# A change to a kernel

A Trainium2 kernel in Tile. Each change is traced through the code before it is run; then its result is given, and at the end why.

## The reference

~~~python
import numpy as np
def setup_inputs():
    return {
        "x": np.random.randn(8192, 8192).astype(np.float32),
    }
def reference(x: np.ndarray) -> np.ndarray:
    return np.std(x, axis=1)
import numpy as _np_drawn
_drawn = setup_inputs
def setup_inputs():
    _np_drawn.random.seed(6380020)
    return _drawn()
~~~

## The kernel

This version passes the check below.

~~~python
from contextlib import ExitStack
import concourse.bass as bass
import concourse.tile as tile
from concourse import bass_utils, mybir
from concourse._compat import with_exitstack
FP32 = mybir.dt.float32
ACTF = mybir.ActivationFunctionType
ALU = mybir.AluOpType
@with_exitstack
def kernel_body(
    ctx: ExitStack,
    tc: tile.TileContext,
    x: bass.AP,
    out: bass.AP,
):
    ctx.enter_context(tc.tile_critical(sync_engine=mybir.EngineType.Pool))
    nc = tc.nc
    P = nc.NUM_PARTITIONS
    R, C = x.shape
    N = float(C)
    F = nc.vector.BN_STATS_FMAX
    SD = nc.vector.BN_STATS_DIM
    AX = mybir.AxisListType.X
    TR = 4
    E = 16
    G = (R // P - TR) // 2
    GA = (R // P - E) // 2
    B0 = 2 * (G - 1)
    T0 = 2 * GA * P
    xg = x[0:T0, :].rearrange("(g p j) m -> g p (j m)", g=GA, p=P, j=2)
    xe = x[T0:R, :].rearrange("(p e) m -> p (e m)", p=P)
    xg = [xg[g] for g in range(GA)] + [xe[:, 2 * k * C:2 * (k + 1) * C] for k in range(G - GA)]
    xt_rows = [xe[:, (E - TR + t) * C:(E - TR + t + 1) * C] for t in range(TR)]
    out_g = out[0:T0].rearrange("(g q) -> g q", q=2 * P)
    out_e = out[T0:R].rearrange("(p e) -> p e", p=P)
    ACT_ROW = 3072
    N_D = float(C - ACT_ROW)
    H = C // 2
    pieces = [(3072, 768), (1536, 1024), (1024, 0), (1024, 512), (512, 0), (512, 0), (256, 0), (256, 0)]
    def sb(name, shape, dt=FP32):
        return ctx.enter_context(nc.sbuf_tensor(name, shape, dt))[:]
    def sem(name):
        return ctx.enter_context(nc.semaphore(name))
    NBUF = 3
    buf = [sb(f"x{i}", [P, 2 * C]) for i in range(NBUF)]
    dump = sb("dump", [P, C], mybir.dt.uint8)
    s_all = sb("s_all", [P, 2 * G + TR])
    q_all = sb("q_all", [P, 2 * G + TR])
    half = sb("half", [P, 2])
    agg = sb("agg", [P, 2 * G + TR - 1 - B0, 2])
    ident = sb("ident", [P, P])
    cinv = sb("cinv", [P, 1])
    nd = sb("nd", [P, 1])
    vN = sb("vN", [P, 2 * G])
    m2 = sb("m2", [P, 2 * G])
    u, w, uq, wq = (sb(n, [P, TR]) for n in ("u", "w", "uq", "wq"))
    t3 = sb("t3", [P, TR - 1])
    warm = sb("warm", [P, 1])
    fin = sb("fin", [P, 2])
    std_e = sb("std_e", [P, E])
    std_g = sb("std_g", [GA, P, 2])
    n_act = sum(1 for _, a in pieces if a)
    n_bn = sum(-(-(n - a) // F) for n, a in pieces)
    tri = sb("tri", [P, 3 * n_act + n_bn * SD])
    q_p = sb("q_p", [P, n_act])
    m_p = sb("m_p", [P, n_act])
    bns = [sb(f"bn{i}", [P, (C - ACT_ROW) // F * SD]) for i in range(2)]
    ps_g = ctx.enter_context(nc.psum_tensor("ps_g", [GA, 2, P], FP32))[:]
    class Line:
        def __init__(self, eng, name):
            self.eng, self.sem, self.n = eng, sem(name), 0
        def did(self, ins):
            ins.then_inc(self.sem, 1)
            self.n += 1
            return self.n
        def need(self, line, n):
            self.eng.wait_ge(line.sem, n)
    V = Line(nc.vector, "v")
    A = Line(nc.scalar, "a")
    Q = Line(nc.gpsimd, "q")
    T = Line(nc.tensor, "t")
    free, token, row_done, squared = sem("free"), sem("token"), sem("row_done"), sem("squared")
    lane = [sem(f"lane{i}") for i in range(NBUF)]
    NT = 4 + len(pieces)
    tail = [sem(f"tail{i}") for i in range(NT)]
    done_g, done_e = sem("done_g"), sem("done_e")
    def landed(g):
        return lane[g % NBUF], 16 * (g // NBUF + 1)
    xl, xa, xb = (buf[k % NBUF] for k in (G - 1, G, G + 1))
    for eng in (nc.vector, nc.scalar):
        eng.addr_align(128, offset=0, max_nops=0)
    def load(dst, src, s):
        nc.sync.dma_start(out=dst, in_=src).then_inc(s, 16)
    for g in range(G):
        if g >= NBUF:
            nc.sync.wait_ge(free, g - NBUF + 1)
        load(buf[g % NBUF], xg[g], lane[g % NBUF])
    nc.sync.wait_ge(free, G - NBUF + 1)
    for i, t in enumerate((0, 1)):
        load(xa[:, i * C:(i + 1) * C], xt_rows[t], tail[i])
    nc.sync.wait_ge(free, G - NBUF + 2)
    for h in range(2):
        load(xb[:, h * H:(h + 1) * H], xt_rows[2][:, h * H:(h + 1) * H], tail[2 + h])
    c0 = 0
    for i, (n, _) in enumerate(pieces):
        load(xb[:, C + c0:C + c0 + n], xt_rows[3][:, c0:c0 + n], tail[4 + i])
        c0 += n
    def q_op(op, *args, **kw):
        Q.need(Q, Q.n)
        return Q.did(op(*args, **kw))
    q_warm = Q.did(nc.gpsimd.memset(warm, 1.0))
    Q.did(nc.gpsimd.memset(ident, 1.0))
    q_ident = q_op(nc.gpsimd.affine_select, out=ident, in_=ident, compare_op=ALU.is_equal,
                   fill=0.0, base=0, pattern=[[-1, P]], channel_multiplier=1)
    Q.did(nc.gpsimd.memset(cinv, 1.0 / N))
    Q.did(nc.gpsimd.memset(nd, N_D))
    for j, a in enumerate(a for _, a in pieces if a):
        Q.did(nc.gpsimd.memset(tri[:, 3 * j:3 * j + 1], float(a)))
    v_group = []
    for g in range(G - 1):
        nc.vector.wait_ge(*landed(g))
        v_group.append(V.did(nc.vector.reduce_sum(
            out=s_all[:, 2 * g:2 * g + 2],
            in_=buf[g % NBUF].rearrange("p (j m) -> p j m", j=2), axis=AX)))
    def squash(src, n, func, acc, scale=1.0):
        A.need(A, A.n)
        return nc.scalar.activation(out=dump[:, 0:n], in_=src, func=func, scale=scale, accum_out=acc)
    LOOPS = (G - 1) // NBUF
    A.need(Q, q_warm)
    A.did(nc.scalar.activation(out=warm, in_=warm, func=ACTF.Sqrt))
    with nc.scalar.Fori(0, LOOPS * 2 * NBUF, 2 * NBUF) as col:
        for b in range(NBUF):
            nc.scalar.wait_ge(token, 1)
            nc.scalar.nop().then_inc(token, -1)
            for j in range(2):
                squash(buf[b][:, j * C:(j + 1) * C], C, ACTF.Square,
                       q_all[:, bass.ds(col + (2 * b + j), 1)]).then_inc(row_done, 1)
                nc.scalar.wait_ge(row_done, 1)
                nc.scalar.nop().then_inc(row_done, -1)
            nc.scalar.nop().then_inc(squared, 1)
    a_group = {}
    for g in range(LOOPS * NBUF, G - 1):
        nc.scalar.wait_ge(*landed(g))
        for j in range(2):
            a_group[g] = A.did(squash(buf[g % NBUF][:, j * C:(j + 1) * C], C, ACTF.Square,
                                      q_all[:, 2 * g + j:2 * g + j + 1]))
    a_groups = A.n
    for g in range(G - 1):
        if g < LOOPS * NBUF:
            nc.tensor.wait_ge(*landed(g))
            nc.tensor.nop().then_inc(token, 1)
        T.need(V, v_group[g])
        if g in a_group:
            T.need(A, a_group[g])
        else:
            nc.tensor.wait_ge(squared, g + 1)
        nc.tensor.nop().then_inc(free, 1)
    def bn_cols(bn, k, src):
        n = src.shape[1]
        for d0 in range(0, n, F):
            V.did(nc.vector.bn_stats(out=bn[:, k * SD:(k + 1) * SD], in_=src[:, d0:min(n, d0 + F)]))
            k += 1
        return k
    def aggregated(out_ap, bn):
        V.need(V, V.n)
        return V.did(nc.vector.bn_aggr(out=out_ap, in_=bn))
    def shared(r, parts):
        bn = bns[r % 2]
        k = 0
        for i, (src, arrived) in enumerate(parts):
            a = ACT_ROW // len(parts)
            qa, sa = (q_all[:, r:r + 1], s_all[:, r:r + 1]) if i == 0 else (half[:, 1:2], half[:, 0:1])
            nc.scalar.wait_ge(*arrived)
            A.did(squash(src[:, 0:a], a, ACTF.Square, qa))
            A.did(squash(src[:, 0:a], a, ACTF.Copy, sa))
            nc.vector.wait_ge(*arrived)
            k = bn_cols(bn, k, src[:, a:src.shape[1]])
        aggregated(agg[:, r - B0, :], bn)
    def joined(out_ap, r0, r1):
        n = r1 - r0
        ndb = nd.to_broadcast((P, n))
        cb = cinv.to_broadcast((P, n))
        dm, dv = agg[:, r0 - B0:r1 - B0, 0], agg[:, r0 - B0:r1 - B0, 1]
        u_, w_ = uq[:, 0:n], wq[:, 0:n]
        q_op(nc.gpsimd.tensor_mul, u_, dm, dm)
        q_op(nc.gpsimd.tensor_add, u_, u_, dv)
        q_op(nc.gpsimd.tensor_mul, u_, u_, ndb)
        q_op(nc.gpsimd.tensor_add, u_, u_, q_all[:, r0:r1])
        q_op(nc.gpsimd.tensor_mul, w_, dm, ndb)
        q_op(nc.gpsimd.tensor_add, w_, w_, s_all[:, r0:r1])
        q_op(nc.gpsimd.tensor_mul, w_, w_, w_)
        q_op(nc.gpsimd.tensor_mul, w_, w_, cb)
        return q_op(nc.gpsimd.tensor_sub, out_ap, u_, w_)
    def v_op(op, *args, **kw):
        V.need(V, V.n)
        return V.did(op(*args, **kw))
    last = landed(G - 1)
    V.need(A, a_groups)
    v_op(nc.vector.scalar_tensor_tensor, out=m2[:, 0:B0], in0=s_all[:, 0:B0], scalar=1.0 / N,
         in1=s_all[:, 0:B0], op0=ALU.mult, op1=ALU.mult)
    v_op(nc.vector.tensor_sub, vN[:, 0:B0], q_all[:, 0:B0], m2[:, 0:B0])
    shared(B0, [(xl[:, 0:C], last)])
    shared(B0 + 1, [(xl[:, C:2 * C], last)])
    a_pair = A.n
    shared(2 * G, [(xa[:, 0:C], (tail[0], 16))])
    V.need(A, a_pair)
    dm, dv = agg[:, 0:2, 0], agg[:, 0:2, 1]
    u_, w_ = u[:, 0:2], w[:, 0:2]
    v_op(nc.vector.tensor_mul, u_, dm, dm)
    v_op(nc.vector.tensor_add, u_, u_, dv)
    v_op(nc.vector.scalar_tensor_tensor, out=u_, in0=u_, scalar=N_D, in1=q_all[:, B0:2 * G],
         op0=ALU.mult, op1=ALU.add)
    V.did(nc.vector.scalar_tensor_tensor(out=w_, in0=dm, scalar=N_D, in1=s_all[:, B0:2 * G],
                                         op0=ALU.mult, op1=ALU.add))
    v_op(nc.vector.scalar_tensor_tensor, out=w_, in0=w_, scalar=1.0 / N, in1=w_,
         op0=ALU.mult, op1=ALU.mult)
    v_groups = v_op(nc.vector.tensor_sub, vN[:, B0:2 * G], u_, w_)
    vg = vN[:, 0:2 * GA].rearrange("p (g j) -> p g j", j=2)
    T.need(V, v_groups)
    T.need(Q, q_ident)
    for j in range(2):
        T.did(nc.tensor.transpose(ps_g[:, j, :], vg[:, :, j], ident))
    shared(2 * G + 1, [(xa[:, C:2 * C], (tail[1], 16))])
    A.need(T, T.n)
    for j in range(2):
        a_std = A.did(nc.scalar.activation(out=std_g[:, :, j], in_=ps_g[:, j, :], func=ACTF.Sqrt,
                                           scale=1.0 / N))
    A.did(nc.scalar.activation(out=std_e[:, 0:E - TR], in_=vN[:, 2 * GA:2 * G], func=ACTF.Sqrt,
                               scale=1.0 / N))
    nc.sync.wait_ge(A.sem, a_std)
    nc.sync.dma_start(out=out_g, in_=std_g.rearrange("g p j -> g (p j)")).then_inc(done_g, 16)
    r = 2 * G + 2
    shared(r, [(xb[:, 0:H], (tail[2], 16)), (xb[:, H:C], (tail[3], 16))])
    v_blocks, a_blocks = V.n, A.n
    c0, k, j = C, 0, 0
    for i, (n, a) in enumerate(pieces):
        src = xb[:, c0:c0 + n]
        if a:
            cnt, mean, m2v = (tri[:, 3 * j + e:3 * j + e + 1] for e in range(3))
            nc.scalar.wait_ge(tail[4 + i], 16)
            A.did(squash(src[:, 0:a], a, ACTF.Copy, mean, scale=1.0 / a))
            A.did(squash(src[:, 0:a], a, ACTF.Square, q_p[:, j:j + 1]))
            if j == 0:
                Q.need(V, v_blocks)
                Q.need(A, a_blocks)
                q_op(nc.gpsimd.tensor_add, s_all[:, r:r + 1], s_all[:, r:r + 1], half[:, 0:1])
                q_op(nc.gpsimd.tensor_add, q_all[:, r:r + 1], q_all[:, r:r + 1], half[:, 1:2])
                q_t3 = joined(t3, 2 * G, r + 1)
            Q.need(A, A.n)
            q_op(nc.gpsimd.tensor_mul, m_p[:, j:j + 1], mean, mean)
            q_op(nc.gpsimd.tensor_mul, m_p[:, j:j + 1], m_p[:, j:j + 1], cnt)
            q_op(nc.gpsimd.tensor_sub, m2v, q_p[:, j:j + 1], m_p[:, j:j + 1])
            j += 1
        nc.vector.wait_ge(tail[4 + i], 16)
        k = bn_cols(tri[:, 3 * n_act:], k, src[:, a:n])
        c0 += n
    A.need(Q, q_t3)
    A.did(nc.scalar.activation(out=std_e[:, E - TR:E - 1], in_=t3, func=ACTF.Sqrt, scale=1.0 / N))
    V.need(Q, Q.n)
    v_fin = aggregated(fin, tri)
    A.need(V, v_fin)
    A.did(nc.scalar.activation(out=std_e[:, E - 1:E], in_=fin[:, 1:2], func=ACTF.Sqrt))
    nc.sync.wait_ge(A.sem, A.n)
    nc.sync.dma_start(out=out_e, in_=std_e).then_inc(done_e, 16)
    nc.sync.wait_ge(done_g, 16)
    nc.sync.wait_ge(done_e, 16)
_INS = ['x']
_OUTS = [((8192,), 'float32')]
def kernel(**inputs):
    import numpy as _np
    import concourse.bacc as _bacc
    import concourse.tile as _tile
    from concourse import mybir as _mybir
    from concourse.bass_utils import run_bass_kernel_spmd as _run
    nc = _bacc.Bacc("TRN2", target_bir_lowering=False, num_devices=1)
    arrays, args = {}, []
    for name in _INS:
        a = _np.ascontiguousarray(inputs[name])
        if a.dtype.kind in "iu":
            a = a.astype(_np.int64)
        arrays[f"in_{name}_dram"] = a
        args.append(nc.dram_tensor(f"in_{name}_dram", a.shape, _mybir.dt.from_np(a.dtype), kind="ExternalInput").ap())
    for i, (shape, dtype) in enumerate(_OUTS):
        dt = _mybir.dt.from_np(_np.dtype(dtype))
        args.append(nc.dram_tensor(f"out_{i}_dram", shape, dt, kind="ExternalOutput").ap())
    with _tile.TileContext(nc) as tc:
        kernel_body(tc, *args)
    r = _run(nc, [arrays], core_ids=[0])
    got = tuple(r.results[0][f"out_{i}_dram"] for i in range(len(_OUTS)))
    return got[0]
~~~

## The check

Each version is built for the chip and then run in the instruction-level simulator with its race detector on. The run must end, and the outputs must be finite and agree with the reference within bounds. A version can fail by a data race, a semaphore race, a deadlock, NaN or inf, wrong values, a read of memory that it has not written, or a refusal by the build. The simulator fills memory that was never written with NaN and refuses most reads of bytes that still belong to an earlier tile. Tile gives a tile its slot at its first write; tiles of one tag take their slots in the order in which the code first writes them, while other ready work may be reordered; a deadlock over slots is found when the kernel is built.

## Change 1, to the kernel above

~~~diff
--- before.py
+++ after.py
@@ -13,8 +13,9 @@
     x: bass.AP,
     out: bass.AP,
 ):
+    nc = tc.nc
+    nc.vector.addr_align(128, offset=0, max_nops=0)
     ctx.enter_context(tc.tile_critical(sync_engine=mybir.EngineType.Pool))
-    nc = tc.nc
     P = nc.NUM_PARTITIONS
     R, C = x.shape
     N = float(C)
@@ -34,37 +35,28 @@
     out_g = out[0:T0].rearrange("(g q) -> g q", q=2 * P)
     out_e = out[T0:R].rearrange("(p e) -> p e", p=P)
     ACT_ROW = 3072
-    N_D = float(C - ACT_ROW)
     H = C // 2
-    pieces = [(3072, 768), (1536, 1024), (1024, 0), (1024, 512), (512, 0), (512, 0), (256, 0), (256, 0)]
+    pieces = [(3072, 1024), (2048, 1024), (1024, 0), (1024, 512), (512, 0), (256, 0), (256, 0)]
     def sb(name, shape, dt=FP32):
         return ctx.enter_context(nc.sbuf_tensor(name, shape, dt))[:]
     def sem(name):
         return ctx.enter_context(nc.semaphore(name))
     NBUF = 3
     buf = [sb(f"x{i}", [P, 2 * C]) for i in range(NBUF)]
-    dump = sb("dump", [P, C], mybir.dt.uint8)
-    s_all = sb("s_all", [P, 2 * G + TR])
-    q_all = sb("q_all", [P, 2 * G + TR])
-    half = sb("half", [P, 2])
-    agg = sb("agg", [P, 2 * G + TR - 1 - B0, 2])
+    dump = sb("dump", [P, B0 + 64], mybir.dt.uint8)
+    s_all, q_all, m2g, vN = (sb(n, [P, B0]) for n in ("s_all", "q_all", "m2g", "vN"))
+    agg = sb("agg", [P, TR + 1, 2])
+    fin = sb("fin", [P, 2])
     ident = sb("ident", [P, P])
-    cinv = sb("cinv", [P, 1])
-    nd = sb("nd", [P, 1])
-    vN = sb("vN", [P, 2 * G])
-    m2 = sb("m2", [P, 2 * G])
-    u, w, uq, wq = (sb(n, [P, TR]) for n in ("u", "w", "uq", "wq"))
-    t3 = sb("t3", [P, TR - 1])
     warm = sb("warm", [P, 1])
-    fin = sb("fin", [P, 2])
     std_e = sb("std_e", [P, E])
     std_g = sb("std_g", [GA, P, 2])
-    n_act = sum(1 for _, a in pieces if a)
-    n_bn = sum(-(-(n - a) // F) for n, a in pieces)
-    tri = sb("tri", [P, 3 * n_act + n_bn * SD])
-    q_p = sb("q_p", [P, n_act])
-    m_p = sb("m_p", [P, n_act])
-    bns = [sb(f"bn{i}", [P, (C - ACT_ROW) // F * SD]) for i in range(2)]
+    counts = [a for _, a in pieces if a]
+    def triples(name, cols, n):
+        return sb(name, [P, 3 * n + sum(-(-c // F) for c in cols) * SD])
+    tris = [triples(f"tri{i}", [C - ACT_ROW], 1) for i in range(2)]
+    tri_h = triples("tri_h", [H - ACT_ROW // 2] * 2, 2)
+    tri = triples("tri", [n - a for n, a in pieces], len(counts))
     ps_g = ctx.enter_context(nc.psum_tensor("ps_g", [GA, 2, P], FP32))[:]
     class Line:
         def __init__(self, eng, name):
@@ -79,7 +71,7 @@
     A = Line(nc.scalar, "a")
     Q = Line(nc.gpsimd, "q")
     T = Line(nc.tensor, "t")
-    free, token, row_done, squared = sem("free"), sem("token"), sem("row_done"), sem("squared")
+    free, token, squared = sem("free"), sem("token"), sem("squared")
     lane = [sem(f"lane{i}") for i in range(NBUF)]
     NT = 4 + len(pieces)
     tail = [sem(f"tail{i}") for i in range(NT)]
@@ -87,8 +79,6 @@
     def landed(g):
         return lane[g % NBUF], 16 * (g // NBUF + 1)
     xl, xa, xb = (buf[k % NBUF] for k in (G - 1, G, G + 1))
-    for eng in (nc.vector, nc.scalar):
-        eng.addr_align(128, offset=0, max_nops=0)
     def load(dst, src, s):
         nc.sync.dma_start(out=dst, in_=src).then_inc(s, 16)
     for g in range(G):
@@ -105,26 +95,27 @@
     for i, (n, _) in enumerate(pieces):
         load(xb[:, C + c0:C + c0 + n], xt_rows[3][:, c0:c0 + n], tail[4 + i])
         c0 += n
-    def q_op(op, *args, **kw):
-        Q.need(Q, Q.n)
-        return Q.did(op(*args, **kw))
     q_warm = Q.did(nc.gpsimd.memset(warm, 1.0))
     Q.did(nc.gpsimd.memset(ident, 1.0))
-    q_ident = q_op(nc.gpsimd.affine_select, out=ident, in_=ident, compare_op=ALU.is_equal,
-                   fill=0.0, base=0, pattern=[[-1, P]], channel_multiplier=1)
-    Q.did(nc.gpsimd.memset(cinv, 1.0 / N))
-    Q.did(nc.gpsimd.memset(nd, N_D))
-    for j, a in enumerate(a for _, a in pieces if a):
-        Q.did(nc.gpsimd.memset(tri[:, 3 * j:3 * j + 1], float(a)))
+    Q.need(Q, Q.n)
+    q_ident = Q.did(nc.gpsimd.affine_select(out=ident, in_=ident, compare_op=ALU.is_equal,
+                                            fill=0.0, base=0, pattern=[[-1, P]],
+                                            channel_multiplier=1))
+    for t, cs in ((tris[0], [ACT_ROW]), (tris[1], [ACT_ROW]), (tri_h, [ACT_ROW // 2] * 2),
+                  (tri, counts)):
+        for j, a in enumerate(cs):
+            q_counts = Q.did(nc.gpsimd.memset(t[:, 3 * j:3 * j + 1], float(a)))
     v_group = []
     for g in range(G - 1):
         nc.vector.wait_ge(*landed(g))
         v_group.append(V.did(nc.vector.reduce_sum(
             out=s_all[:, 2 * g:2 * g + 2],
             in_=buf[g % NBUF].rearrange("p (j m) -> p j m", j=2), axis=AX)))
-    def squash(src, n, func, acc, scale=1.0):
-        A.need(A, A.n)
-        return nc.scalar.activation(out=dump[:, 0:n], in_=src, func=func, scale=scale, accum_out=acc)
+    dumps = iter(range(B0, B0 + 64))
+    def squash(src, n, func, acc, to=None, **kw):
+        to = dump[:, bass.ds(to, 1)] if to is not None else dump[:, next(dumps):][:, 0:1]
+        ins = nc.scalar.activation(out=to.to_broadcast((P, n)), in_=src, func=func, accum_out=acc, **kw)
+        return ins
     LOOPS = (G - 1) // NBUF
     A.need(Q, q_warm)
     A.did(nc.scalar.activation(out=warm, in_=warm, func=ACTF.Sqrt))
@@ -133,11 +124,9 @@
             nc.scalar.wait_ge(token, 1)
             nc.scalar.nop().then_inc(token, -1)
             for j in range(2):
-                squash(buf[b][:, j * C:(j + 1) * C], C, ACTF.Square,
-                       q_all[:, bass.ds(col + (2 * b + j), 1)]).then_inc(row_done, 1)
-                nc.scalar.wait_ge(row_done, 1)
-                nc.scalar.nop().then_inc(row_done, -1)
-            nc.scalar.nop().then_inc(squared, 1)
+                k = col + (2 * b + j)
+                ins = squash(buf[b][:, j * C:(j + 1) * C], C, ACTF.Square, q_all[:, bass.ds(k, 1)], to=k)
+            ins.then_inc(squared, 1)
     a_group = {}
     for g in range(LOOPS * NBUF, G - 1):
         nc.scalar.wait_ge(*landed(g))
@@ -155,109 +144,66 @@
         else:
             nc.tensor.wait_ge(squared, g + 1)
         nc.tensor.nop().then_inc(free, 1)
-    def bn_cols(bn, k, src):
-        n = src.shape[1]
-        for d0 in range(0, n, F):
-            V.did(nc.vector.bn_stats(out=bn[:, k * SD:(k + 1) * SD], in_=src[:, d0:min(n, d0 + F)]))
-            k += 1
-        return k
-    def aggregated(out_ap, bn):
-        V.need(V, V.n)
-        return V.did(nc.vector.bn_aggr(out=out_ap, in_=bn))
-    def shared(r, parts):
-        bn = bns[r % 2]
-        k = 0
-        for i, (src, arrived) in enumerate(parts):
-            a = ACT_ROW // len(parts)
-            qa, sa = (q_all[:, r:r + 1], s_all[:, r:r + 1]) if i == 0 else (half[:, 1:2], half[:, 0:1])
-            nc.scalar.wait_ge(*arrived)
-            A.did(squash(src[:, 0:a], a, ACTF.Square, qa))
-            A.did(squash(src[:, 0:a], a, ACTF.Copy, sa))
+    class Row:
+        def __init__(self, tri, counts):
+            self.tri, self.counts, self.j, self.k = tri, counts, 0, 3 * len(counts)
+        def take(self, src, a, arrived):
+            n = src.shape[1]
+            if a:
+                assert self.counts[self.j] == a
+                mean, m2 = (self.tri[:, 3 * self.j + e:3 * self.j + e + 1] for e in (1, 2))
+                nc.scalar.wait_ge(*arrived)
+                A.did(squash(src[:, 0:a], a, ACTF.Copy, mean, scale=1.0 / a))
+                A.need(A, A.n)
+                A.did(squash(src[:, 0:a], a, ACTF.Square, m2, scale=-1.0, bias=mean))
+                self.j += 1
             nc.vector.wait_ge(*arrived)
-            k = bn_cols(bn, k, src[:, a:src.shape[1]])
-        aggregated(agg[:, r - B0, :], bn)
-    def joined(out_ap, r0, r1):
-        n = r1 - r0
-        ndb = nd.to_broadcast((P, n))
-        cb = cinv.to_broadcast((P, n))
-        dm, dv = agg[:, r0 - B0:r1 - B0, 0], agg[:, r0 - B0:r1 - B0, 1]
-        u_, w_ = uq[:, 0:n], wq[:, 0:n]
-        q_op(nc.gpsimd.tensor_mul, u_, dm, dm)
-        q_op(nc.gpsimd.tensor_add, u_, u_, dv)
-        q_op(nc.gpsimd.tensor_mul, u_, u_, ndb)
-        q_op(nc.gpsimd.tensor_add, u_, u_, q_all[:, r0:r1])
-        q_op(nc.gpsimd.tensor_mul, w_, dm, ndb)
-        q_op(nc.gpsimd.tensor_add, w_, w_, s_all[:, r0:r1])
-        q_op(nc.gpsimd.tensor_mul, w_, w_, w_)
-        q_op(nc.gpsimd.tensor_mul, w_, w_, cb)
-        return q_op(nc.gpsimd.tensor_sub, out_ap, u_, w_)
-    def v_op(op, *args, **kw):
-        V.need(V, V.n)
-        return V.did(op(*args, **kw))
-    last = landed(G - 1)
+            for d0 in range(a, n, F):
+                V.did(nc.vector.bn_stats(out=self.tri[:, self.k:self.k + SD],
+                                         in_=src[:, d0:min(n, d0 + F)]))
+                self.k += SD
+            self.a = A.n
+        def aggregate(self, out_ap):
+            V.need(Q, q_counts)
+            V.need(A, self.a)
+            V.need(V, V.n)
+            return V.did(nc.vector.bn_aggr(out=out_ap, in_=self.tri[:, 0:self.k]))
     V.need(A, a_groups)
-    v_op(nc.vector.scalar_tensor_tensor, out=m2[:, 0:B0], in0=s_all[:, 0:B0], scalar=1.0 / N,
-         in1=s_all[:, 0:B0], op0=ALU.mult, op1=ALU.mult)
-    v_op(nc.vector.tensor_sub, vN[:, 0:B0], q_all[:, 0:B0], m2[:, 0:B0])
-    shared(B0, [(xl[:, 0:C], last)])
-    shared(B0 + 1, [(xl[:, C:2 * C], last)])
-    a_pair = A.n
-    shared(2 * G, [(xa[:, 0:C], (tail[0], 16))])
-    V.need(A, a_pair)
-    dm, dv = agg[:, 0:2, 0], agg[:, 0:2, 1]
-    u_, w_ = u[:, 0:2], w[:, 0:2]
-    v_op(nc.vector.tensor_mul, u_, dm, dm)
-    v_op(nc.vector.tensor_add, u_, u_, dv)
-    v_op(nc.vector.scalar_tensor_tensor, out=u_, in0=u_, scalar=N_D, in1=q_all[:, B0:2 * G],
-         op0=ALU.mult, op1=ALU.add)
-    V.did(nc.vector.scalar_tensor_tensor(out=w_, in0=dm, scalar=N_D, in1=s_all[:, B0:2 * G],
-                                         op0=ALU.mult, op1=ALU.add))
-    v_op(nc.vector.scalar_tensor_tensor, out=w_, in0=w_, scalar=1.0 / N, in1=w_,
-         op0=ALU.mult, op1=ALU.mult)
-    v_groups = v_op(nc.vector.tensor_sub, vN[:, B0:2 * G], u_, w_)
+    V.did(nc.vector.scalar_tensor_tensor(out=m2g, in0=s_all, scalar=1.0 / N, in1=s_all,
+                                         op0=ALU.mult, op1=ALU.mult))
+    V.need(V, V.n)
+    v_groups = V.did(nc.vector.tensor_sub(vN, q_all, m2g))
     vg = vN[:, 0:2 * GA].rearrange("p (g j) -> p g j", j=2)
     T.need(V, v_groups)
     T.need(Q, q_ident)
     for j in range(2):
         T.did(nc.tensor.transpose(ps_g[:, j, :], vg[:, :, j], ident))
-    shared(2 * G + 1, [(xa[:, C:2 * C], (tail[1], 16))])
-    A.need(T, T.n)
-    for j in range(2):
-        a_std = A.did(nc.scalar.activation(out=std_g[:, :, j], in_=ps_g[:, j, :], func=ACTF.Sqrt,
-                                           scale=1.0 / N))
-    A.did(nc.scalar.activation(out=std_e[:, 0:E - TR], in_=vN[:, 2 * GA:2 * G], func=ACTF.Sqrt,
-                               scale=1.0 / N))
+    last = landed(G - 1)
+    parts = [[(xl[:, 0:C], ACT_ROW, last)], [(xl[:, C:2 * C], ACT_ROW, last)],
+             [(xa[:, 0:C], ACT_ROW, (tail[0], 16))], [(xa[:, C:2 * C], ACT_ROW, (tail[1], 16))],
+             [(xb[:, h * H:(h + 1) * H], ACT_ROW // 2, (tail[2 + h], 16)) for h in range(2)]]
+    for r, ps in enumerate(parts):
+        row = Row(tris[r % 2] if r < 4 else tri_h, [a for _, a, _ in ps])
+        for p in ps:
+            row.take(*p)
+        v_rows = row.aggregate(agg[:, r, :])
+        if r == 1:
+            A.need(T, T.n)
+            for j in range(2):
+                a_std = A.did(nc.scalar.activation(out=std_g[:, :, j], in_=ps_g[:, j, :],
+                                                   func=ACTF.Sqrt, scale=1.0 / N))
+            A.did(nc.scalar.activation(out=std_e[:, 0:E - TR - 2], in_=vN[:, 2 * GA:B0],
+                                       func=ACTF.Sqrt, scale=1.0 / N))
     nc.sync.wait_ge(A.sem, a_std)
     nc.sync.dma_start(out=out_g, in_=std_g.rearrange("g p j -> g (p j)")).then_inc(done_g, 16)
-    r = 2 * G + 2
-    shared(r, [(xb[:, 0:H], (tail[2], 16)), (xb[:, H:C], (tail[3], 16))])
-    v_blocks, a_blocks = V.n, A.n
-    c0, k, j = C, 0, 0
+    row = Row(tri, counts)
+    c0 = C
     for i, (n, a) in enumerate(pieces):
-        src = xb[:, c0:c0 + n]
-        if a:
-            cnt, mean, m2v = (tri[:, 3 * j + e:3 * j + e + 1] for e in range(3))
-            nc.scalar.wait_ge(tail[4 + i], 16)
-            A.did(squash(src[:, 0:a], a, ACTF.Copy, mean, scale=1.0 / a))
-            A.did(squash(src[:, 0:a], a, ACTF.Square, q_p[:, j:j + 1]))
-            if j == 0:
-                Q.need(V, v_blocks)
-                Q.need(A, a_blocks)
-                q_op(nc.gpsimd.tensor_add, s_all[:, r:r + 1], s_all[:, r:r + 1], half[:, 0:1])
-                q_op(nc.gpsimd.tensor_add, q_all[:, r:r + 1], q_all[:, r:r + 1], half[:, 1:2])
-                q_t3 = joined(t3, 2 * G, r + 1)
-            Q.need(A, A.n)
-            q_op(nc.gpsimd.tensor_mul, m_p[:, j:j + 1], mean, mean)
-            q_op(nc.gpsimd.tensor_mul, m_p[:, j:j + 1], m_p[:, j:j + 1], cnt)
-            q_op(nc.gpsimd.tensor_sub, m2v, q_p[:, j:j + 1], m_p[:, j:j + 1])
-            j += 1
-        nc.vector.wait_ge(tail[4 + i], 16)
-        k = bn_cols(tri[:, 3 * n_act:], k, src[:, a:n])
+        row.take(xb[:, c0:c0 + n], a, (tail[4 + i], 16))
         c0 += n
-    A.need(Q, q_t3)
-    A.did(nc.scalar.activation(out=std_e[:, E - TR:E - 1], in_=t3, func=ACTF.Sqrt, scale=1.0 / N))
-    V.need(Q, Q.n)
-    v_fin = aggregated(fin, tri)
+    A.need(V, v_rows)
+    A.did(nc.scalar.activation(out=std_e[:, E - TR - 2:E - 1], in_=agg[:, :, 1], func=ACTF.Sqrt))
+    v_fin = row.aggregate(fin)
     A.need(V, v_fin)
     A.did(nc.scalar.activation(out=std_e[:, E - 1:E], in_=fin[:, 1:2], func=ACTF.Sqrt))
     nc.sync.wait_ge(A.sem, A.n)
~~~

### Trace

**Step 1. The diff in order.**
- `nc.vector.addr_align` moves ahead of `tile_critical`; the scalar engine's call goes.
- `N_D` goes. `pieces` becomes seven entries with ACT shares 1024, 1024, 512.
- `dump` shrinks to 122 bytes per partition. `s_all`, `q_all`, `m2g` and `vN` have B0 columns. `agg` is [P, 5, 2]. `half`, `cinv`, `nd`, `u`, `w`, `t3`, `q_p` and `m_p` go.
- `tris[0..1]`, `tri_h` and `tri` hold ACT triples followed by `bn_stats` triples.
- `row_done` goes. `squash` loses `A.need(A, A.n)` and writes through a broadcast output.
- In the loop, the second activation itself increments `squared`.
- `shared` and `joined` become `Row.take` and `Row.aggregate`. Transposes come before the shared rows, and the output square roots are regrouped.

**Step 2. Sizes.** G = 30, GA = 24, B0 = 58, LOOPS = 9. The pieces sum to 3072+2048+1024+1024+512+256+256 = 8192. With F = 512, `tris` holds 3 + 10·6 = 63 columns, and `take` walks d0 from 3072 to 8192, ten chunks. `tri_h` holds 6 + 10·6 = 66: five chunks per half. For `tri`, the remainders 2048, 1024, 1024, 512, 512, 256, 256 give 4+2+2+1+1+1+1 = 12 chunks, so 9 + 72 = 81. The final `self.k` equals each width, so no stale column is aggregated. Space shrinks, since an 8192-byte `dump` is gone.

**Step 3. The dump columns.** Does `dumps` run out or collide? The loop uses k = 0..53. Outside it, groups 27 and 28 take 4 columns, rows 0 to 3 take 8, row 4 takes 4, and the pieces take 6: 22 of 64, starting at column 58. Every activation has its own byte, so the removed self-waits leave no write overlap between two instructions. Within one instruction the step is 0 and the byte is never read. The Trainium skill does not forbid that for an engine output.

**Step 4. The loop without `row_done`.** First trip: col = 0, b = 0, k = 0 and 1. The second activation carries `.then_inc(squared, 1)`, so tensor's `wait_ge(squared, 1)` is met at its completion. Middle trip: col = 24, columns 24..29. Last: col = 48, columns 48..53, `squared` reaching 27. Does the increment also cover the first activation's read of the buffer? "PSUM — Partial Sum Buffer" in the Trainium skill says the ScalarE queue is strict FIFO and that engine-attached updates fire on completion. That supports the order, although it does not spell out in-order completion for ACT as it does for matmuls. The same reliance carries `V.need(A, a_groups)` over loop columns 0..53 of `q_all`. This remains a small risk.

**Step 5. Group variances.** `V.need(A, a_groups)` waits for 1 + 4 = 5. `s_all` is written by VectorE itself. Does the first `scalar_tensor_tensor` wait for the last `reduce_sum`? There is no `V.need(V, V.n)` before it, where the old `v_op` had one. No wait runs through ACT: `a_group[28]` waits only for `landed(28)`. The last reduction writes `s_all[:, 56:58]`, and the next VectorE instruction reads `s_all`, a same-engine read-after-write. The Trainium skill's VectorE page says the DRAIN does not make such a read safe without a semaphore.

Could another wait imply it? VectorE's waits at that point are the lane waits and A ≥ 5. Neither depends on V's count 29. Lane 28 landing only needs older frees. This read is therefore unordered: a first finding.

**Step 6. The triples' arithmetic.** Copy with scale 1/a accumulates the mean into column 1. `A.need(A, A.n)` precedes `Square` with scale -1 and bias=mean, so column 2 receives the sum of (mean − x)², the same M2 quantity as before. `q_counts` is the last memset's number, waited for before each aggregation. An odd number of triples was already passed to `bn_aggr` by the old `tri`. The values are sound if ordering holds.

**Step 7. Reuse of `tris`.** `Row(tris[r % 2] ...)` gives rows 0 and 2 `tris[0]`, rows 1 and 3 `tris[1]`. VectorE reads `self.tri[:, 0:self.k]` in `bn_aggr` for row 0. For row 2 ACT writes `tris[0][:, 1:2]` after only `nc.scalar.wait_ge(*arrived)`, that is tail[0] ≥ 16. Formerly ACT wrote separate `q_all` and `s_all` columns, and only VectorE touched `bns`.

Does something earlier in ACT's stream wait for row 0's aggregation? After row 1 ACT does `A.need(T, T.n)`. The transposes wait for `v_groups`, which precedes row 0 on VectorE. The semaphore tail[0] comes from a load gated by `free` ≥ 28, incremented after group 27, also before row 0. `A.need(A, A.n)` concerns ACT alone. `A.need(V, v_rows)` comes only after the pieces. No chain exists.

Count check: with `v_groups` = 29 + 2 = 31, row 0's ten `bn_stats` reach 41 and `bn_aggr` is 42. ACT never waits for V ≥ 42 before row 2's Copy. The write of the new mean and the read of the old mean are unordered. If VectorE lags, row 0 gets row 2's mean. Rows 1 and 3 repeat this on `tris[1]`. This is a certain missing edge, whatever the usual timing.

**Step 8. The remaining places.** Row 4 uses `tri_h` and the pieces use `tri`, each once. `agg[:, :, 1]` gives 5 columns for `std_e[:, 10:15]`, guarded by `v_rows`. `vN[:, 48:58]` gives ten for `std_e[:, 0:10]`. The transposes read 48 columns of `vN`, and `ps_g` is read after both. `a_std` covers both halves of `std_g` before the DMA. No cyclic wait appears: VectorE waits on A counts that ACT reaches without any later V count.

**Step 9. Weighing.** Two missing orders stand: the `s_all` read directly after the last `reduce_sum`, and ACT's overwrite of `tris[r % 2]` against the earlier `bn_aggr`. The first is met earlier in program order; the second crosses engines with no path between them. Both are accesses to the same SBUF bytes that nothing orders. Typical timing may leave the values right, so a race report should precede any wrong value. The forecast is a data race.

Verdict before the run: it fails with a data race (chance of passing: 5 in 100).

### Result

The version was refused by the build.

~~~text
AssertionError: Activation output 0 (dump): the access pattern [[122, 128], [0, 8192]] ([step, count] pairs, steps in elements) names some elements more than once. No semaphore wait can go between two writes of one instruction, and bass does not define which of them stays (an accumulating DMA loses additions). Name each element once, or split the instruction into several, each waiting for the one before to complete.
  line 233, in kernel: kernel_body(tc, *args)
  line 128, in kernel_body: ins = squash(buf[b][:, j * C:(j + 1) * C], C, ACTF.Square, q_all[:, bass.ds(k, 1)], to=k)
  line 117, in squash: ins = nc.scalar.activation(out=to.to_broadcast((P, n)), in_=src, func=func, accum_out=acc, **kw)
~~~

## Trying a fix

The message refuses `dump`, an output with pairs [122, 128] and [0, 8192]. The row is 58 + 64 = 122 bytes over P = 128 partitions, and `to.to_broadcast((P, n))` with n = C repeats one byte 8192 times. It fires at the loop's `squash` call, and the `next(dumps)` branch has the same slip. A repair must give every element its own byte. Separate rows for every activation do not fit beside three 65536-byte buffers, so one 8192-byte `dump` is shared, and each reuse needs the removed waits: `A.need(A, A.n)` and, in the loop, `row_done`. The refusal also hid the gaps of steps 5 and 7: a self-wait before the first read of `s_all`, and separate `tris` for four rows, close those.

~~~diff
--- before.py
+++ after.py
@@ -44,5 +44,5 @@
     NBUF = 3
     buf = [sb(f"x{i}", [P, 2 * C]) for i in range(NBUF)]
-    dump = sb("dump", [P, B0 + 64], mybir.dt.uint8)
+    dump = sb("dump", [P, C], mybir.dt.uint8)
     s_all, q_all, m2g, vN = (sb(n, [P, B0]) for n in ("s_all", "q_all", "m2g", "vN"))
     agg = sb("agg", [P, TR + 1, 2])
@@ -55,5 +55,5 @@
     def triples(name, cols, n):
         return sb(name, [P, 3 * n + sum(-(-c // F) for c in cols) * SD])
-    tris = [triples(f"tri{i}", [C - ACT_ROW], 1) for i in range(2)]
+    tris = [triples(f"tri{i}", [C - ACT_ROW], 1) for i in range(4)]
     tri_h = triples("tri_h", [H - ACT_ROW // 2] * 2, 2)
     tri = triples("tri", [n - a for n, a in pieces], len(counts))
@@ -72,5 +72,5 @@
     Q = Line(nc.gpsimd, "q")
     T = Line(nc.tensor, "t")
-    free, token, squared = sem("free"), sem("token"), sem("squared")
+    free, token, row_done, squared = sem("free"), sem("token"), sem("row_done"), sem("squared")
     lane = [sem(f"lane{i}") for i in range(NBUF)]
     NT = 4 + len(pieces)
@@ -102,5 +102,5 @@
                                             fill=0.0, base=0, pattern=[[-1, P]],
                                             channel_multiplier=1))
-    for t, cs in ((tris[0], [ACT_ROW]), (tris[1], [ACT_ROW]), (tri_h, [ACT_ROW // 2] * 2),
+    for t, cs in (*((t, [ACT_ROW]) for t in tris), (tri_h, [ACT_ROW // 2] * 2),
                   (tri, counts)):
         for j, a in enumerate(cs):
@@ -112,9 +112,7 @@
             out=s_all[:, 2 * g:2 * g + 2],
             in_=buf[g % NBUF].rearrange("p (j m) -> p j m", j=2), axis=AX)))
-    dumps = iter(range(B0, B0 + 64))
-    def squash(src, n, func, acc, to=None, **kw):
-        to = dump[:, bass.ds(to, 1)] if to is not None else dump[:, next(dumps):][:, 0:1]
-        ins = nc.scalar.activation(out=to.to_broadcast((P, n)), in_=src, func=func, accum_out=acc, **kw)
-        return ins
+    def squash(src, n, func, acc, **kw):
+        A.need(A, A.n)
+        return nc.scalar.activation(out=dump[:, 0:n], in_=src, func=func, accum_out=acc, **kw)
     LOOPS = (G - 1) // NBUF
     A.need(Q, q_warm)
@@ -126,6 +124,9 @@
             for j in range(2):
                 k = col + (2 * b + j)
-                ins = squash(buf[b][:, j * C:(j + 1) * C], C, ACTF.Square, q_all[:, bass.ds(k, 1)], to=k)
-            ins.then_inc(squared, 1)
+                squash(buf[b][:, j * C:(j + 1) * C], C, ACTF.Square,
+                       q_all[:, bass.ds(k, 1)]).then_inc(row_done, 1)
+                nc.scalar.wait_ge(row_done, 1)
+                nc.scalar.nop().then_inc(row_done, -1)
+            nc.scalar.nop().then_inc(squared, 1)
     a_group = {}
     for g in range(LOOPS * NBUF, G - 1):
@@ -170,4 +171,5 @@
             return V.did(nc.vector.bn_aggr(out=out_ap, in_=self.tri[:, 0:self.k]))
     V.need(A, a_groups)
+    V.need(V, V.n)
     V.did(nc.vector.scalar_tensor_tensor(out=m2g, in0=s_all, scalar=1.0 / N, in1=s_all,
                                          op0=ALU.mult, op1=ALU.mult))
@@ -184,5 +186,5 @@
              [(xb[:, h * H:(h + 1) * H], ACT_ROW // 2, (tail[2 + h], 16)) for h in range(2)]]
     for r, ps in enumerate(parts):
-        row = Row(tris[r % 2] if r < 4 else tri_h, [a for _, a, _ in ps])
+        row = Row(tris[r] if r < 4 else tri_h, [a for _, a, _ in ps])
         for p in ps:
             row.take(*p)
~~~

Every output element is now named once, and each activation waits for the previous use of `dump`. The two unordered accesses of steps 5 and 7 are closed as well. The larger `dump` and two more 252-byte `tris` leave the small tensors under about 5 KiB beside 204800 bytes, which fits. The added waits concern only their own engine, so no cycle arises. Remaining risks are the moved `addr_align` and the `Square` with a bias pointer, neither yet simulated. Chance of passing: 82 in 100.

The patched version was refused by the build.

~~~text
IndexError: For AP AP { tensor: Py(0x7f96523adb20), offset: Int(0), ap: BoxedI64Pairs([[58, 128], [1, 58]]), const_val: None, runtime_checks: RuntimeChecks(None), dep_tracking_offset: None }, index DynSlice(start=RuntimeValue(val=BinaryOp(left=RuntimeValue(val=RegisterHandles(handles=(RegisterHandle(name="Activation_Activation_tile_std_kernel_fori_201_i_snap_204", engine=Activation),)), min_val=0, max_val=53, guaranteed_mod_val=0, out_of_modulus=1), right=RuntimeValue(val=5, min_val=5, max_val=5, guaranteed_mod_val=0, out_of_modulus=5), op=add), min_val=5, max_val=58, guaranteed_mod_val=0, out_of_modulus=1), size=1, step=1), with start_max=58, for dimension 1 is out of range [0, 58). This range may be overly conservative - you can refine it with nc.s_assert_within/ge/le()
  line 235, in kernel: kernel_body(tc, *args)
[cut]
~~~

### A second try, on top of the first

The `dump` refusal is gone; a second fault it hid now shows. The message gives the loop register `max_val=53` and adds 5, so `start_max=58` lies outside [0, 58). `Fori(0, 54, 6)` really starts its last trip at 48, and 48 + 5 = 53, but the build knows only the bound 53 for `col`. The pairs [58, 128] and [1, 58] fit `q_all`, which the change shrank from 2 * 30 + 4 = 64 columns to B0 = 58; the tail is cut, so the indexed line is likely the loop's `q_all[:, bass.ds(k, 1)]`, the only such index left. Unless that range is refined, as the message offers, the tensor must contain column 58. A width of 2 * G = 60 does so without touching a check, and `tensor_sub` then takes the first B0 columns. The other three tensors are never indexed by a register.

~~~diff
--- before.py
+++ after.py
@@ -45,5 +45,6 @@
     buf = [sb(f"x{i}", [P, 2 * C]) for i in range(NBUF)]
     dump = sb("dump", [P, C], mybir.dt.uint8)
-    s_all, q_all, m2g, vN = (sb(n, [P, B0]) for n in ("s_all", "q_all", "m2g", "vN"))
+    s_all, m2g, vN = (sb(n, [P, B0]) for n in ("s_all", "m2g", "vN"))
+    q_all = sb("q_all", [P, 2 * G])
     agg = sb("agg", [P, TR + 1, 2])
     fin = sb("fin", [P, 2])
@@ -175,5 +176,5 @@
                                          op0=ALU.mult, op1=ALU.mult))
     V.need(V, V.n)
-    v_groups = V.did(nc.vector.tensor_sub(vN, q_all, m2g))
+    v_groups = V.did(nc.vector.tensor_sub(vN, q_all[:, 0:B0], m2g))
     vg = vN[:, 0:2 * GA].rearrange("p (g j) -> p g j", j=2)
     T.need(V, v_groups)
~~~

The largest start the build can assume, 58, is now inside 60 columns. The loop still writes columns 0 to 53 and groups 27 and 28 write 54 to 57, so `q_all[:, 0:B0]` is fully written and the last two columns are never read. The cost is 8 bytes per partition. No wait changes. What remains is whatever the two refusals hid: the early `addr_align` and the squares with a bias pointer. Chance of passing: 84 in 100.

The patched version passed the check.

The run confirms that the patched version passes, though not on a chip. The first refusal is cured, since no activation names a `dump` element twice. The second try only satisfies the build's range check: no trip of the loop reaches column 58, with or without the wider `q_all`, and the message itself says that its range may be overly conservative. The second try says "likely" of an omitted line; the printed code leaves no other register index of that width. Given up are the small `dump`, waitless activations and `squared` on the activation itself. The `A.need(A, A.n)` inside `take` now repeats the one in `squash`. The hunks for steps 5 and 7 were not tested alone.

## Why change 1 failed

The builder's rule, stated in its first message, is that one instruction names each output element at most once, because no wait can go between two writes of one instruction. That nobody reads the byte makes no difference. Before the change `dump[:, 0:n]` kept to it.

The second refusal rests on another rule: a register-held start is checked by the range that the build knows for it, not by the values that the loop takes. The unchanged kernel kept to that one through the spare columns of its wider `q_all`.

On a chip. The build refuses this version, so no program exists and nothing reaches a chip.

The trace in hindsight. Step 3 went wrong. It saw "Within one instruction the step is 0 and the byte is never read" and let that pass for want of a rule against it. It tested collisions between instructions but not among the 8192 writes of one. In the passing kernel `to_broadcast` serves only inputs, such as `ndb` and `cb`.

Step 4 listed the true last columns, "48..53", and no step held the build's bound for `col` against the shrunken `q_all`.

Step 9 then ranked races above builder checks that come before any simulation. The gaps of steps 5 and 7 follow from the printed code, but no run reported them. The patched version closes both, with `V.need(V, V.n)` before `scalar_tensor_tensor` and with four `tris`.

To carry over. When a change gives an instruction a new output view, write out its [step, count] pairs: the build refuses a view that names an element more than once, as a `to_broadcast` view with a step of 0 and a count above 1 does, even if nobody reads the bytes. When it shrinks a tensor indexed by a loop register, add the largest offset to the bound the build knows for the register, and either keep that column inside or, where the true range is smaller, state it with one of the assertions that the message names.
